# A change to a kernel

A Trainium2 kernel in Tile. Each change is traced through the code before it is run; then its result is given, and at the end why.

## The inputs

From the reference program:

~~~python
D_MODEL = 1024
BATCH = 1
SEQ = 1024
DEPTH = 1
DEC_BATCH = 1
DEC_SEQ = 32
PAST_LEN = 256
CHUNK = 64
GLA_HEADS = 4
GLA_DK = 64
GLA_DV = 128
GLA_LR = 16
GLA_GATE_TAU = 16.0
GDN_HEADS = 4
GDN_DK = 128
GDN_DV = 128
CONV_W = 4
GLA_QK = GLA_HEADS * GLA_DK
GLA_V = GLA_HEADS * GLA_DV
GDN_QK = GDN_HEADS * GDN_DK
GDN_V = GDN_HEADS * GDN_DV
GDN_QKV = 2 * GDN_QK + GDN_V
D_MIX = GLA_V + GDN_V
IN_SIZES = (GLA_QK, GLA_QK, GLA_V, GLA_LR, GLA_V, GDN_QKV, GDN_HEADS, GDN_HEADS, GDN_V)
N_IN = GLA_QK * 2 + GLA_V * 2 + GLA_LR + GDN_QKV + 2 * GDN_HEADS + GDN_V
PEER_HEADS = 8
PEER_QDIM = 256
PEER_HALF = PEER_QDIM // 2
N_KEYS = 128
N_EXPERTS = N_KEYS * N_KEYS
PEER_TOPK = 16
PEER_BLOCK = 256
NORM_EPS = 1e-6
kernel_name = "hymba_gla_gdn_peer_stream_step"
_drawn_inputs = setup_inputs
def setup_inputs(seed: int = 0) -> dict:
    key = jax.random.key(seed)
    ks = jax.random.split(key, 24)
    f32 = jnp.float32
    nrm = lambda k, shape, scale: jax.random.normal(k, shape, f32) * scale
    dt = jnp.exp(jax.random.uniform(ks[12], (DEPTH, GDN_HEADS), f32, math.log(1e-3), math.log(1e-1)))
    return {
        "x_prompt": nrm(ks[0], (BATCH, SEQ, D_MODEL), 1.0),
        "x_sample": nrm(ks[1], (DEC_BATCH, DEC_SEQ, D_MODEL), 1.0),
        "state_gla": nrm(ks[2], (DEPTH, DEC_BATCH, GLA_HEADS, GLA_DK, GLA_DV), 0.1),
        "state_gdn": nrm(ks[3], (DEPTH, DEC_BATCH, GDN_HEADS, GDN_DK, GDN_DV), 0.1),
        "state_gdn_conv": nrm(ks[4], (DEPTH, DEC_BATCH, CONV_W - 1, GDN_QKV), 1.0),
        "norm_mix_w": 1.0 + nrm(ks[5], (DEPTH, D_MODEL), 0.02),
        "w_in": nrm(ks[6], (DEPTH, D_MODEL, N_IN), D_MODEL ** -0.5),
        "gla_w_gk2": nrm(ks[7], (DEPTH, GLA_LR, GLA_QK), GLA_LR ** -0.5),
        "gla_b_gk": nrm(ks[8], (DEPTH, GLA_QK), 0.1),
        "gla_norm_w": 1.0 + nrm(ks[9], (DEPTH, GLA_DV), 0.02),
        "gdn_conv_w": nrm(ks[10], (DEPTH, CONV_W, GDN_QKV), CONV_W ** -0.5),
        "gdn_a_log": jnp.log(jax.random.uniform(ks[11], (DEPTH, GDN_HEADS), f32, 1.0, 16.0)),
        "gdn_dt_bias": jnp.log(jnp.expm1(dt)),
        "gdn_norm_w": 1.0 + nrm(ks[13], (DEPTH, GDN_DV), 0.02),
        "w_out": nrm(ks[14], (DEPTH, D_MIX, D_MODEL), D_MIX ** -0.5),
        "norm_ffn_w": 1.0 + nrm(ks[15], (DEPTH, D_MODEL), 0.02),
        "peer_wq": nrm(ks[16], (DEPTH, D_MODEL, PEER_HEADS * PEER_QDIM), D_MODEL ** -0.5),
        "peer_k1": nrm(ks[17], (DEPTH, PEER_HEADS, N_KEYS, PEER_HALF), PEER_HALF ** -0.5),
        "peer_k2": nrm(ks[18], (DEPTH, PEER_HEADS, N_KEYS, PEER_HALF), PEER_HALF ** -0.5),
        "peer_u": nrm(ks[19], (DEPTH, N_EXPERTS, D_MODEL), D_MODEL ** -0.5),
        "peer_v": nrm(ks[20], (DEPTH, N_EXPERTS, D_MODEL), D_MODEL ** -0.5),
        "norm_final_w": 1.0 + nrm(ks[21], (D_MODEL,), 0.02),
    }
def setup_inputs(seed=0):
    import zlib
    import numpy as np
    out = dict(_drawn_inputs(seed))
    spreads = {}
    factors = {'gla_norm_w': 6.87,
     'gdn_norm_w': 7.304,
     'norm_ffn_w': 8.0,
     'peer_wq': 4.343,
     'peer_k1': 4.385,
     'peer_k2': 4.439,
     'peer_u': 4.698,
     'peer_v': 4.214,
     'norm_final_w': 2.745}
    for name, (base, spread) in spreads.items():
        noise = np.random.default_rng([zlib.crc32(name.encode()), seed]).standard_normal(out[name].shape)
        drawn = base * np.exp(spread * noise) if base else spread * noise
        out[name] = __import__('jax').numpy.asarray(drawn.astype(out[name].dtype))
    for name, factor in factors.items():
        out[name] = (out[name] * factor).astype(out[name].dtype)
    return out
~~~

## The kernel

This version passes the check below. Parts that the changes do not touch are left out, as marked.

~~~python
from contextlib import ExitStack, nullcontext
from itertools import chain
import numpy as np
import concourse.bass as bass
import concourse.tile as tile
from concourse import mybir
from concourse._compat import with_exitstack
from concourse.masks import make_identity
F32 = mybir.dt.float32
F32R = mybir.dt.float32r
I32 = mybir.dt.int32
U8 = mybir.dt.uint8
U16 = mybir.dt.uint16
# ... lines 14 to 17 left out
P = 128
D = 1024
KB = D // P
SEQ = 1024
DEC = 32
NT = SEQ // P
# ... lines 24 to 26 left out
NCAND = 50
LENS = [16, 8, 5, 4, 3, 2, 2, 2]
OFFS = [0, 16, 24, 29, 33, 36, 38, 40, 42, 43, 44, 45, 46, 47, 48, 49]
PROJ = [[0, 1, "S"], [2, 3, 4], [5, 6, 7]]
GROUPS = [[0], [1, "S"], [2, 3], [4, 5], [6, 7]]
DENSE = [2, 3, 4, 5]
CB = 4
OB = 2
# ... lines 35 to 40 stand in the diff
WB = 2
UB = 3
VB = 5
NG = NT + 1 - len(DENSE)
WDB = 3
# ... lines 46 to 50 left out
def bc(ap, shape):
    return ap.to_broadcast(shape)
@with_exitstack
def layer_kernel(ctx: ExitStack, tc: tile.TileContext, A: dict):
    nc = tc.nc
    mm = nc.tensor.matmul
    const = ctx.enter_context(tc.tile_pool(name="const", bufs=1))
# ... lines 58 to 63 stand in the diff
    mc = mctx.enter_context(tc.tile_pool(name="mc", bufs=1))
    mx = mctx.enter_context(tc.tile_pool(name="mx", bufs=1))
    nbank = [0]
    def bank(name, stream=None):
        if stream is None:
            nbank[0] += 1
            stream = ("rt", "gla", "rt", "gla", "gdA", "gdB")[nbank[0] % 6]
        return psum.tile([P, 512], F32, name=name, tag=stream, bufs=1 if stream in ("gdA", "gdB") else 2)
# ... lines 72 to 80 left out
    tri = mc.tile([P, P], F32, name="tri")
    nc.gpsimd.memset(tri, 1.0)
    nc.gpsimd.affine_select(out=tri, in_=tri, pattern=[[1, P]], base=0, channel_multiplier=-1,
                            compare_op=ALU.is_ge, fill=0.0)
    stc = mc.tile([P, P], F32, name="stc")
    nc.gpsimd.memset(stc, 1.0)
    nc.gpsimd.affine_select(out=stc, in_=stc, pattern=[[-1, P]], base=-1, channel_multiplier=1,
                            compare_op=ALU.is_ge, fill=0.0)
    iota128 = const.tile([P, P], F32, name="iota128")
    nc.gpsimd.iota(iota128, pattern=[[1, P]], base=0, channel_multiplier=0,
# ... lines 91 to 95 left out
    nc.vector.tensor_scalar(noffs, offs, -1.0, 1.0, op0=ALU.mult, op1=ALU.add)
# ... lines 97 to 100 left out
    def ntok(t):
        return DEC if t == "S" else P
    xres, h2d, xdram = {}, {}, {}
    MD = sum(ntok(t) for t in DENSE)
    dcol = {t: i * P for i, t in enumerate(DENSE)}
    h2Td = dram.tile([P, KB, MD], F32, name="h2Td")
    where, d_sm, d_qk, d_cv, d_tm = {}, [], [], [], []
    for g, ts in enumerate(PROJ):
        for i, t in enumerate(ts):
            where[t] = g, i
        n = i * P + ntok(t)
        d_sm.append(dram.tile([64, n], F32, name=f"d_sm{g}"))
        d_qk.append(dram.tile([P, 4, n], F32, name=f"d_qk{g}"))
# ... lines 114 to 123 stand in the diff
            junk = gp.tile([P, D], F32, name="rs_junk", tag="vg", bufs=VB)
        nc.scalar.activation(junk[:n], x, AF.Square, accum_out=ss[:n])
        return inverse_rms(ss, n, pool)
    def inverse_rms(ss, n, pool):
        r = pool.tile([P, 1], F32, name="rs_r", bufs=3)
        nc.scalar.activation(r[:n], ss[:n], AF.Ln, bias=eps[:n], scale=1.0 / D)
        nc.scalar.activation(r[:n], r[:n], AF.Exp, scale=-0.5)
        return r
    def transpose_rows(dst, off, src, n, halves=(0, 1), stream=None):
        for half in halves:
            p = bank("ptr", stream)
# ... lines 135 to 151 left out
    for g, ts in enumerate(PROJ):
        aA.append(mc.tile([P, len(ts), 4], F32, name=f"aA{g}"))
        egA.append(mc.tile([P, len(ts), 12], F32, name=f"egA{g}"))
        nrA.append(mc.tile([P, len(ts), 20], F32, name=f"nrA{g}"))
# ... lines 156 to 159 left out
    def frame_gates(g, p1, smT, dtb, nexa):
        ni = len(PROJ[g])
        a, eg = aA[g], egA[g]
        sm = p1.tile([P, ni, 8], F32, name="sm")
        if len(pieces(g)) > 1:
            nc.vector.memset(sm, 0.0)
        p = bank("psm", "rt")
        for i0, i1, n in pieces(g):
# ... lines 168 to 171 left out
        S3 = [P, ni, 4]
        x = p1.tile(S3, F32, name="gx")
# ... lines 174 to 192 left out
    def frame_norms(g, p1, ss, ib):
        ni = len(PROJ[g])
        nr = nrA[g]
        for i0, i1, n in pieces(g):
            nc.vector.tensor_scalar(ss[:n, i0:i1], ss[:n, i0:i1], EPS, None, op0=ALU.add)
        ln = p1.tile([P, ni, 8], F32, name="lnn")
        nc.scalar.activation(ln, ss, AF.Ln)
        nc.scalar.activation(nr[:, :, 0:4], ln[:, :, 0:4], AF.Exp, scale=-0.5)
        nc.scalar.activation(nr[:, :, 8:12], ln[:, :, 4:8], AF.Exp, scale=0.5)
        nc.vector.tensor_scalar(nr[:, :, 0:4], nr[:, :, 0:4], 128 ** -0.5, None, op0=ALU.mult)
        nc.vector.tensor_tensor(nr[:, :, 4:8], nr[:, :, 0:4], nr[:, :, 0:4], op=ALU.mult)
        nc.vector.tensor_tensor(ib, ib, ss[:, :, 4:8], op=ALU.mult)
        nc.vector.reciprocal(nr[:, :, 12:16], ib)
        nc.vector.tensor_scalar(nr[:, :, 16:20], nr[:, :, 12:16], -1.0, None, op0=ALU.mult)
    pk = {}
    def project(g):
        tiles = PROJ[g]
        ni = len(tiles)
        N = (ni - 1) * P + ntok(tiles[-1])
        first, last = g == 0, g == len(PROJ) - 1
        sample = tiles[-1] == "S"
        streams = ("pv", "pv", "gla", "gla", "rt", "gdA", "gdB") if first else ("pv",)
        turn = [0]
        def pbank(name):
            turn[0] += 1
            return bank(name, streams[turn[0] % len(streams)])
        xin = []
        for t in tiles:
            x = rt.tile([P, D], F32, name="x", tag="xr", bufs=2)
            nc.sync.dma_start(x[:ntok(t)], A["xs"] if t == "S" else A["xp"][t * P:(t + 1) * P, :])
            xin.append(x)
            if t == tiles[0]:
                nmix = rt.tile([P, D], F32, name="nmix", tag="wqb", bufs=4)
                nc.sync.dma_start(nmix, bass.AP(tensor=A["nmix"].tensor, offset=A["nmix"].offset, ap=[[0, P], [1, D]]))
        hh = p1.tile([P, KB, 3 * P], F32R, name="hh")
        hl = p1.tile([P, KB, 3 * P], F32R, name="hl")
        def chunk(src):
            w = rt.tile(list(src.shape), F32, name="w", tag="wqb", bufs=4)
            nc.sync.dma_start(w, src)
            wh = p1.tile(list(src.shape), F32R, name="wh", tag="wh", bufs=WB)
            wl = p1.tile(list(src.shape), F32R, name="wl", tag="wl", bufs=WB)
            return split(wh, wl, w)
# ... lines 235 to 242 stand in the diff
            for half in range(2):
                p = pbank("ptr")
                for j in range(4):
                    b = (half * 4 + j) * P
                    nc.tensor.transpose(p[:, j * P:j * P + n], x[:n, b:b + P], ident[:n, :n])
                ks = slice(half * 4, half * 4 + 4)
                split(hh[:, ks, i * P:i * P + n], hl[:, ks, i * P:i * P + n],
                      p.rearrange("p (j t) -> p j t", j=4)[:, :, :n])
            yield None
        def by_channel(src):
            p = pbank("pcm")
            for kh in range(2):
                w = chunk(src[kh])
                for a, b in ((w[0], hh), (w[0], hl), (w[1], hh)):
                    for k in range(4):
                        mm(p[:, :N], a[:, k], b[:, kh * 4 + k, :N], start=b is hh and a is w[0] and kh + k == 0,
                           stop=a is w[1] and kh * 4 + k == KB - 1)
            return p
        def row_tile():
            return p1.tile([P, 3 * P], F32, name="row", bufs=2)
        if first:
            cw = pk["cw"] = p1.tile([P, 12, 4], F32, name="cw")
            nc.sync.dma_start(cw, A["convw"])
            pk["gw"] = p1.tile([P, 2, P], F32, name="gw")
# ... lines 267 to 269 left out
            pk["hist"] = p1.tile([P, 12, 3], F32, name="hist")
            nc.vector.memset(pk["hist"], 0.0)
            pk["tails"] = p1.tile([P, 12, 3], F32, name="tails")
            nc.sync.dma_start(pk["tails"], A["sconv"])
            pk["dtb"] = row_bcast("dtb", A["dtb"], 4, p1)
            nexa = pk["nexa"] = row_bcast("nexa", A["alog"], 4, p1)
            nc.scalar.activation(nexa, nexa, AF.Exp)
            nc.vector.tensor_scalar(nexa, nexa, -1.0, None, op0=ALU.mult)
# ... lines 278 to 282 left out
        ib = frame_gates(g, p1, row, pk["dtb"], pk["nexa"])
        yield None
        ss = p1.tile([P, ni, 8], F32, name="ssn")
# ... lines 286 to 298 left out
        for u in range(16):
# ... lines 300 to 311 left out
            ci = p1.tile([P, 3 * P + 3], F32, name="ci", bufs=1)
# ... lines 313 to 334 left out
        for u in range(6):
            c, hf = divmod(u, 2)
            acc = [pbank("ptm") for _ in range((ni + 1) // 2)]
# ... lines 338 to 368 left out
    def inputs(t):
# ... lines 370 to 378 left out
        mixT[t] = rt.tile([P, KB, n], F32, name="mixT", tag="mixS" if t == "S" else "mixT", bufs=1 if t == "S" else 3)
        return gdn_free(t, cv), gla(t, qk, sml[:33])
    def by_token(t, c):
        n = ntok(t)
        g, c0 = where[t][0], where[t][1] * P
        x = mx.tile([P, 512], F32, name=f"tm{c}", tag="tm", bufs=TM)
        nc.sync.dma_start(x[:n], d_tm[g][c, c0:c0 + n, :])
        return x
    def mtile(t, shape, name, tag=None, bufs=1):
        if t != "S":
            return mx.tile(shape, F32, name=name, tag=tag or name, bufs=bufs)
        tag = "s_" + (f"{tag}_{int(np.prod(shape[1:]))}" if tag in ("w1k", "w2k") else name)
        return sp.tile(shape, F32, name=name, tag=tag, bufs=SB.get(tag, 1))
    def out_proj(tiles):
        for t in tiles:
            xres[t] = rt.tile([P, D], F32, name="xr", bufs=2)
            nc.sync.dma_start(xres[t][:ntok(t)], A["xs"] if t == "S" else A["xp"][t * P:(t + 1) * P, :])
        for half in range(8):
            w = rt.tile([P, KB, P], F32, name="wch", tag="wqb", bufs=4)
            nc.sync.dma_start(w, A["wout"][half])
            for t in tiles:
                n = ntok(t)
                p = bank("pwo", "rt")
                for kb in range(KB):
                    mm(p[:n, :P], mixT[t][:, kb, :], w[:, kb, :], start=(kb == 0), stop=(kb == KB - 1))
                xs = xres[t][:n, half * P:(half + 1) * P]
                nc.vector.tensor_tensor(xs, xs, p[:n, :P], op=ALU.add)
            yield None
        for t in tiles:
            n = ntok(t)
            xdram[t] = dram.tile([n, D], F32, name=f"xd_{t}")
            nc.sync.dma_start(xdram[t], xres[t][:n])
    def route(tiles):
        offs = {}
        N = 0
        for t in tiles:
            offs[t] = N
            N += ntok(t)
# ... lines 417 to 435 stand in the diff
            p = bank("pq", "rt")
            for kb in range(KB):
                mm(p[:, :N], w[:, kb, :], h2T[:, kb, :], start=(kb == 0), stop=(kb == KB - 1))
            qb = rt.tile([P, N], F32, name="qb", bufs=2)
            nc.scalar.copy(qb, p[:, :N])
            ps = bank("psc", "rt")
            for i, t in enumerate(tiles):
                n = ntok(t)
                mm(ps[:n, i * P:(i + 1) * P], qb[:, offs[t]:offs[t] + n], w[:, KB, :], start=True, stop=True)
            for i, t in enumerate(tiles):
# ... lines 446 to 452 stand in the diff
                nc.vector.max(vt[t][:n, b, 8:16], sc2[:n])
                nc.vector.max_index(it[t][:n, b, 8:16], vt[t][:n, b, 8:16], sc2[:n])
            yield None
            if tiles == GROUPS[0] and (b + 1) % (16 // SP0) == 0:
                h = (b + 1) // 2
                yield from select(tiles[0], vt[tiles[0]], it[tiles[0]], h - 8 // SP0, h)
        if tiles != GROUPS[0]:
            chosen.extend((t, vt[t], it[t]) for t in tiles)
    def routing(tiles):
        yield from out_proj(tiles)
        yield from route(tiles)
    def gla(t, qk, glrT):
        n = ntok(t)
        st = "rt" if t == "S" else "gla"
        gv, g1 = by_token(t, 0), by_token(t, 1)
        if t == "S":
            S = mtile(t, [P, 2, P], "s1_S", tag="w1k", bufs=8)
            nc.sync.dma_start(S, A["sgla"].rearrange("(c two) d e -> (two d) c e", two=2))
        else:
            S = S1["P"]
        px = bank("pgx", st)
# ... lines 474 to 477 left out
        nc.vector.scalar_tensor_tensor(la[:n], xg[:n], -1.0, xg[:n], op0=ALU.mult, op1=ALU.min)
# ... lines 479 to 481 left out
        pg = bank("pgc", st)
# ... lines 483 to 489 left out
        nc.vector.tensor_tensor(qe, qk[:, 0:2], eG, op=ALU.mult)
        pr = bank("pgr", st)
# ... lines 492 to 501 left out
        for lv in range(-1, n.bit_length() - 1):
            if lv < 0:
                qh, kh = qk[:, 0:2], qk[:, 2:4]
            else:
# ... lines 506 to 515 left out
                for c in range(2):
                    nc.vector.tensor_tensor(out=qh[:, c].rearrange("p (b x) -> p b x", x=s),
                                            in0=qk[:, c].rearrange("p (b x) -> p b x", x=2 * s)[:, :, s:],
                                            in1=E4[:, c, :, s:], op=ALU.mult)
                nc.vector.tensor_tensor(kh, qk[:, 2:4], E, op=ALU.mult)
            pa = [bank("pga0", st), bank("pga1", st)]
            w = n if lv < 0 else n // 2
# ... lines 523 to 525 left out
            for h in range(4):
                src = pa[h % 2][:n, (h // 2) * w:(h // 2 + 1) * w]
                dst, msk = att[:n, h, :], lmu[:n, (lv if lv >= 0 else 7), :n]
                if lv >= 0:
# ... lines 530 to 534 left out
        po = [bank("pgo0", st), bank("pgo1", st)]
# ... lines 536 to 543 left out
        pS = bank("pgs", st)
# ... lines 545 to 548 left out
        for c in range(2):
            nc.vector.scalar_tensor_tensor(S[:, c, :], S[:, c, :], eG[:, c, n - 1:n], pS[:, c * P:(c + 1) * P],
                                           op0=ALU.mult, op1=ALU.add)
        if t == "S":
            nc.sync.dma_start(A["o_gla_s"].rearrange("(c two) d e -> (two d) c e", two=2), S)
        transpose_rows(mixT[t], 0, mix, n, halves=[0], stream=st)
    def head_norm(n, o, rq, gate, mix=None):
        which = "A" if rq is None else "B"
# ... lines 557 to 563 stand in the diff
            nc.vector.tensor_tensor(ss[:n], ss[:n], rq[:n, 4:8], op=ALU.mult)
        nc.scalar.activation(ss[:n], ss[:n], AF.Ln, bias=eps[:n], scale=1.0 / 128)
        nc.scalar.activation(ss[:n], ss[:n], AF.Exp, scale=-0.5)
        if rq is not None:
            nc.vector.tensor_tensor(ss[:n], ss[:n], rq[:n, 0:4], op=ALU.mult)
        for h in range(4):
            nc.vector.scalar_tensor_tensor(mix[:n, h * P:(h + 1) * P], o[h],
                                           ss[:n, h:h + 1], gate[:n, h * P:(h + 1) * P],
                                           op0=ALU.mult, op1=ALU.mult)
        return mix
    def gdn_free(t, cv):
        n = ntok(t)
# ... lines 576 to 581 left out
        pd = bank("pdd", st)
# ... lines 583 to 586 left out
        nc.vector.tensor_tensor(out=dec[:n], in0=dec[:n], in1=bc(tri[:n, None, :n], [n, 4, n]), op=ALU.mult)
        yield None
        pc = bank("pdc", st)
# ... lines 590 to 593 left out
        for h in range(4):
            nc.vector.scalar_tensor_tensor(LT[:n, h, :], pc[:n, h * n:(h + 1) * n], br2[:n, h:h + 1],
                                           dec[:n, h, :], op0=ALU.mult, op1=ALU.mult)
        yield None
        pq = bank("pdq", st)
# ... lines 599 to 601 left out
        nc.vector.tensor_tensor(QK[:n], pq[:n, :4 * n].rearrange("p (h t) -> p h t", h=4), dec[:n], op=ALU.mult)
        def v3(p):
            return p[:n, :4 * n].rearrange("p (h t) -> p h t", h=4)
        X = mtile(t, [P, 4, n], "X", tag="w2k", bufs=W2)
        XT = mtile(t, [P, 4, n], "XT", tag="w2k", bufs=W2)
        idb = bc(ident[:n, None, :n], [n, 4, n])
        nlv = n.bit_length() - 1
        for lv in range(nlv):
            if lv == 0:
                ML = mtile(t, [P, 4, n], "ML", tag="w2k", bufs=W2)
                nc.vector.tensor_tensor(ML[:n], LT[:n], bc(lm0[:n, None, :n], [n, 4, n]), op=ALU.mult)
                nc.vector.tensor_tensor(XT[:n], idb, ML[:n], op=ALU.subtract)
                p = bank("pi0", st)
                for h in range(4):
                    nc.tensor.transpose(p[:n, h * n:(h + 1) * n], ML[:n, h, :], ident[:n, :n])
                nc.vector.tensor_tensor(X[:n], idb, v3(p), op=ALU.subtract)
                yield None
                continue
            s = 1 << lv
            p1 = bank("pi1", st)
# ... lines 622 to 628 stand in the diff
                xv = x[:n].rearrange("p h (b x) -> p (h b) x", x=2 * s)[:, :, half * s:(half + 1) * s]
                nc.vector.tensor_tensor(xv, xv, p[:n, :2 * n].rearrange("p (c x) -> p c x", x=s), op=ALU.subtract)
            yield None
            w = n // 2
            p23 = bank("pi2", st)
            p3, p2 = p23[:, :2 * n], p23[:, 2 * n:4 * n]
            if lv < nlv - 1:
                for h in range(4):
                    mm(p3[:n, h * w:(h + 1) * w], XT[:n, h, :], blk(T1[:n, h, :], 0), start=True, stop=True)
            for h in range(4):
                mm(p2[:n, h * w:(h + 1) * w], T1[:n, h, :], blk(XT[:n, h, :], 1), start=True, stop=True)
            if lv < nlv - 1:
# ... lines 641 to 644 left out
    def gdn_state(t):
        n = ntok(t)
        if t == "S":
            S = mx.tile([P, 4, P], F32, name="s2_S", tag="w2k", bufs=W2)
            nc.sync.dma_start(S, A["sgdn"].rearrange("h d e -> d h e"))
        else:
            S = S2["P"]
# ... lines 652 to 655 left out
        pk = bank("pdk", "gdB")
        for h in range(4):
            nc.tensor.transpose(pk[:n, h * P:(h + 1) * P], cv[:, 4 + h, :], ident)
        kt = mx.tile(H4, F32, name="kt", tag="w2k", bufs=W2)
        nc.scalar.copy(kt[:n], pk[:n].rearrange("p (h d) -> p h d", h=4))
        yield None
        pv = bank("pdv", "gdB")
        for h in range(4):
            nc.tensor.transpose(pv[:n, h * P:(h + 1) * P], cv[:, 8 + h, :], ident)
        vy = mx.tile(H4, F32, name="vy", tag="w2k", bufs=W2)
        nc.vector.tensor_tensor(vy[:n], pv[:n].rearrange("p (h d) -> p h d", h=4),
                                bc(nr[:n, 8:12, None], [n, 4, P]), op=ALU.mult)
        yield None
        p = bank("pks", "gdB")
# ... lines 670 to 672 left out
        for h in range(4):
            nc.vector.scalar_tensor_tensor(ry[:n, h, :], p[:n, h * P:(h + 1) * P], eg[:n, h:h + 1], vy[:n, h, :],
                                           op0=ALU.mult, op1=ALU.subtract)
        yield None
        py = bank("py", "gdB")
        for h in range(4):
            mm(py[:n, h * P:(h + 1) * P], XT[:n, h, :], ry[:n, h, :], start=True, stop=True)
        z = mx.tile(H4, F32, name="z", tag="w2k", bufs=W2)
        nc.vector.tensor_tensor(z[:n], py[:n].rearrange("p (h d) -> p h d", h=4), bc(nbr2[:n, :, None], [n, 4, P]),
                                op=ALU.mult)
        zd = mx.tile(H4, F32, name="zd", tag="w2k", bufs=W2)
        nc.vector.tensor_tensor(out=zd[:n], in0=z[:n], in1=bc(eg[:n, 4:8, None], [n, 4, P]), op=ALU.mult)
        yield None
        p = bank("pqs", "gdB")
        for h in range(4):
            mm(p[:n, h * P:(h + 1) * P], cv[:, h, :], S[:, h, :], start=True, stop=True)
        o = mx.tile([P, 512], F32, name="od", tag="w2k", bufs=W2)
        o3 = o.rearrange("p (h d) -> p h d", h=4)
        nc.vector.tensor_tensor(o3[:n], p[:n].rearrange("p (h d) -> p h d", h=4), bc(eg[:n, 0:4, None], [n, 4, P]),
                                op=ALU.mult)
        yield None
        p = bank("pqz", "gdB")
        for h in range(4):
            mm(p[:n, h * P:(h + 1) * P], QK[:n, h, :], z[:n, h, :], start=True, stop=True)
        nc.vector.tensor_tensor(o[:n], o[:n], p[:n], op=ALU.add)
        yield None
        p = bank("pds", "gdB")
        for h in range(4):
            mm(p[:, h * P:(h + 1) * P], kt[:n, h, :], zd[:n, h, :], start=True, stop=True)
        for h in range(4):
            nc.vector.scalar_tensor_tensor(S[:, h, :], S[:, h, :], eg[:, 8 + h:9 + h], p[:, h * P:(h + 1) * P],
                                           op0=ALU.mult, op1=ALU.add)
# ... lines 705 to 707 left out
        head_norm(n, [o[:n, h * P:(h + 1) * P] for h in range(4)], nr, g2, o)
        yield None
        transpose_rows(mixT[t], 0, o, n, halves=[1], stream="gdB")
    def select(t, vt, it, h0=0, h1=8):
        n, H = ntok(t), h1 - h0
# ... lines 713 to 729 stand in the diff
            nc.vector.max(scv[:n, h, 8:16], ca2[:n])
            nc.vector.max_index(pos[:n, h, 8:16], scv[:n, h, 8:16], ca2[:n])
# ... lines 732 to 752 stand in the diff
            if q < 8:
                nc.vector.copy_predicated(base, M4[:, q - 1], bc(offs[:n, q - 1:q, None], S3))
# ... lines 755 to 766 stand in the diff
        nc.scalar.copy(i2, T[:, :, :, 0])
        if t not in DENSE:
            row_numbers(t, hs)
# ... lines 770 to 785 stand in the diff
    def mark_end():
        running[0] = False
        yield None
# ... lines 789 to 795 stand in the diff
        for i, x in enumerate((ff[:n, 0, :], ff[:n, 1, :], gate[:n])):
            nc.tensor.transpose(p[:, i * n:(i + 1) * n], x, ident[:n, :n])
        fw = gx.tile([P, 3, P], F32, name="gmf")
        nc.scalar.copy(fw[:, :, :n], p[:, :3 * n].rearrange("p (a t) -> p a t", a=3))
        f1, f2, gT = [fw[:, i, :] for i in range(3)]
        for ch in range(n // GT):
            st = gx.tile([P, P, GT], F32, name="gst", bufs=2)
            for q in range(GT // 4):
                t0 = ch * GT + q * 4
                Aq = gx.tile([P, 4, P], F32, name="gA", tag="gab", bufs=6)
                Bq = gx.tile([P, 4, P], F32, name="gB", tag="gab", bufs=6)
                nc.vector.tensor_tensor(Bq, bc(iota128[:, None, :], [P, 4, P]), bc(f2[:, t0:t0 + 4, None], [P, 4, P]),
                                        op=ALU.is_equal)
                nc.vector.tensor_tensor(Aq, bc(iota128[:, None, :], [P, 4, P]), bc(f1[:, t0:t0 + 4, None], [P, 4, P]),
# ... lines 810 to 812 left out
                pm = bank("pgm", ("gla", "gdA", "gla", "gdB")[q % 4])
# ... lines 814 to 819 left out
    def dense_in():
        M = MD
        hl = dn.tile([P, KB, M], F32R, name="hl")
        hh = dn.tile([P, KB, M], F32R, name="hh")
        hp = []
        for kb in range(KB):
            hx = dn.tile([P, M], F32, name="hx", tag="w", bufs=3)
# ... lines 827 to 833 stand in the diff
            G = dv.tile([P, M // GT, CB, GT], F32, name="G", bufs=2)
            if j > 0:
                nc.sync.dma_start(G, gd[:, j].rearrange("p c (b f) -> p c b f", b=CB))
            ws, vs = [], []
            for b in range(CB):
                blk = j * CB + b
                ux = dv.tile([P, KB, P], F32, name="ux", tag="vx", bufs=4)
                (nc.scalar if blk < 1 else nc.sync).dma_start(ux, A["ut"][blk])
                uh = dv.tile([P, KB, P], F32R, name="uh", bufs=2)
                ul = dv.tile([P, KB, P], F32R, name="ul", bufs=2)
                with tc.high_priority() if blk < 1 else nullcontext():
                    u = split(uh, ul, ux)
                w = dn.tile([P, M], F32, name="w", bufs=3)
                pD = bank("pD", "rt")
                for kb in range(KB):
                    mm3(pD, (u[0][:, kb, :], u[1][:, kb, :]), hp[kb], kb == 0, kb == KB - 1)
# ... lines 850 to 855 left out
                nc.vector.tensor_tensor(w3, w3, G[:, :, b, :], op=ALU.mult)
                wh = dv.tile([P, M], F32R, name="wh", bufs=CB)
                wl = dv.tile([P, M], F32R, name="wl", bufs=CB)
                ws.append(split(wh, wl, w))
                vx = dv.tile([P, D], F32, name="vx", tag="vx", bufs=4)
                nc.sync.dma_start(vx, vrows[blk])
# ... lines 862 to 879 stand in the diff
            final_norm(a, dv, nf)
            nc.sync.dma_start(A["yp"][t * P:(t + 1) * P, :], a)
    def load_nfin(dst):
        nc.sync.dma_start(dst, bass.AP(tensor=A["nfin"].tensor, offset=A["nfin"].offset, ap=[[0, P], [1, D]]))
    def final_norm(x, pool, nf):
        r = rms_scale(x, P, pool)
        nc.vector.scalar_tensor_tensor(x, x, r, nf, op0=ALU.mult, op1=ALU.mult)
    def idx_of(ap):
# ... lines 888 to 894 stand in the diff
    def prepare_rows(t):
        _, _, gate, ef, ei = picked[t]
        n = ntok(t)
        eiT = gs.tile([P, P], I32, name="eiT", bufs=NG)
        pe = bank("pe", "rt")
        nc.tensor.transpose(pe[:, :n], ef[:n], ident[:n, :n])
        nc.vector.tensor_copy(eiT[:, :n], pe[:, :n])
        if t == "S":
            ei, gate = spread(ei, "eiS", I32), spread(gate, "gateS", F32)
        return ei, eiT, gate
    def spread(x, name, dtype):
        y = gs.tile([P, DEC], dtype, name=name)
# ... lines 907 to 909 left out
    def u_phase(t, ei, eiT, gate):
        act = gs.tile([P, P], F32, name="act", bufs=2)
        h2 = ge.tile([P, D], F32, name="h2", bufs=1)
        slots = DEC if t == "S" else P
        if t == "S":
            for c in range(4):
                nc.sync.dma_start(h2[c * DEC:(c + 1) * DEC], h2d[t])
        else:
            nc.sync.dma_start(h2, h2d[t])
        yield None
        for k in range(slots):
            e = t == 0 or k % 4 < 3
            g = (ge if e else gp).tile([P, D], F32, name="ug", bufs=UB if e else 1)
            nc.gpsimd.indirect_dma_start(out=g, out_offset=None, in_=A["u"], in_offset=idx_of(ei[:, k:k + 1]))
            nc.vector.scalar_tensor_tensor(g, g, 1.0, h2, op0=ALU.mult, op1=ALU.mult,
                                           accum_out=act[:, k:k + 1])
            yield None
        with tc.high_priority():
            nc.scalar.activation(act[:, :slots], act[:, :slots], AF.Gelu_apprx_tanh)
            if t in EARLY:
                mixer_tables()
            nc.vector.tensor_tensor(act[:, :slots], act[:, :slots], gate[:, :slots], op=ALU.mult)
            wT = gs.tile([P, P], F32, name="wT", bufs=2)
            pw = bank("pw", "pv")
            if t == "S":
                for c in range(4):
                    cs = slice(c * DEC, (c + 1) * DEC)
                    mm(pw[cs, :DEC], act[:, :DEC], ident[:, cs], start=True, stop=True, tile_position=(0, c * DEC))
            else:
                nc.tensor.transpose(pw[:, :P], act, ident)
            nc.scalar.copy(wT[:, :ntok(t)], pw[:, :ntok(t)])
        ready[t] = eiT, wT
    def v_phase(t, more):
        eiT, wT = ready[t]
        pv = [bank("pv0", "pv"), bank("pv1", "pv")]
# ... lines 945 to 947 left out
            wd = gp.tile([P, 4, 32], F32, name="wd", bufs=WDB)
# ... lines 949 to 969 left out
        x = gp.tile([P, D], F32, name="xf", tag="vg", bufs=VB)
        if t == "S":
            nc.gpsimd.memset(x, 0.0)
            for c in range(4):
                nc.sync.dma_start(x[c * 32:c * 32 + ns], xdram[t][c * ns:(c + 1) * ns])
        else:
            nc.sync.dma_start(x, xdram[t])
        for half in range(2):
            cs = slice(half * 512, (half + 1) * 512)
            nc.vector.tensor_tensor(x[:, cs], x[:, cs], pv[half], op=ALU.add)
        nf = gp.tile([P, D], F32, name="nf", tag="vg", bufs=VB)
# ... lines 981 to 987 left out
    def urgent(gen):
        while True:
# ... lines 990 to 993 left out
    def some(gen, n, pace=1):
        while n is None or n > 0:
            for _ in range(pace):
                if next(gen, 0) == 0:
                    return
            n = n and n - 1
            yield None
    def values(t, more):
        return urgent(v_phase(t, more))
    def weave(*gens):
        gens = [g for g in gens if g is not None]
        while gens:
            for g in list(gens):
                if next(g, 0) == 0:
                    gens.remove(g)
    ready = {}
    p1ctx = ExitStack()
    p1 = p1ctx.enter_context(tc.tile_pool(name="p1", bufs=1))
# ... lines 1012 to 1020 stand in the diff
        s = 1 << i
        nb = P // (2 * s)
        lm = lm0 if i == 0 else lmw
        nc.gpsimd.memset(lm, 1.0)
# ... lines 1025 to 1033 stand in the diff
                                        compare_op=ALU.is_ge, fill=0.0)
        nc.vector.tensor_copy(lmu[:, i, :], lm)
    nc.vector.tensor_copy(lmu[:, 7, :], ident)
    gk2 = mc.tile([33, 256], F32, name="gk2")
    nc.vector.memset(gk2, 0.0)
    nc.sync.dma_start(gk2[:16], A["gk2"])
    nc.sync.dma_start(gk2[32:33], A["bgk"])
    S1, S2 = {}, {}
    S1["P"] = mc.tile([P, 2, P], F32, name="s1_P")
    S2["P"] = mc.tile([P, 4, P], F32, name="s2_P")
# ... lines 1044 to 1049 stand in the diff
    for g, ks in COMING.items():
        for k in ks[1:]:
            coming[k] = coming[ks[0]]
    for k in range(NT + 1):
        parts = [selecting(), some(behind, BGN[k])]
        if k in coming:
            last = coming[k] is not coming.get(k + 1)
            parts.append(some(coming[k], None if last else 13, 1 if not last else CP))
        if k:
            parts.append(gdn_state(k - 1) if k != 2 else chain(gdn_state(1), gdn_state("S")))
# ... lines 1060 to 1065 left out
        weave(*parts)
        if k == 2:
            spctx.close()
            ge = ctx.enter_context(tc.tile_pool(name="ge", bufs=1, side="right", reuse_waits="tile"))
        if k in coming and last and k + 1 not in coming:
            p1ctx.close()
            gp = ctx.enter_context(tc.tile_pool(name="gp", bufs=1, side="right", reuse_waits="tile"))
        for g in GROUPS:
            if k and max(t for t in g if t != "S") == k - 1:
                if g is GROUPS[0]:
                    with tc.high_priority():
                        weave(routing(g))
                        weave(selecting())
                else:
                    behind = chain(behind, routing(g))
    nc.sync.dma_start(A["o_gla_p"].rearrange("(c two) d e -> (two d) c e", two=2), S1["P"])
    nc.sync.dma_start(A["o_gdn_p"].rearrange("h d e -> d h e"), S2["P"])
    mctx.close()
    gx = rctx.enter_context(tc.tile_pool(name="gx", bufs=1, reuse_waits="tile"))
    dn = ctx.enter_context(tc.tile_pool(name="dn", bufs=1, side="right", reuse_waits="tile"))
    running = [True]
# ... lines 1087 to 1096 stand in the diff
        prev = t
    weave(values(prev, True))
OUTS = dict(yp=(SEQ, D), ys=(DEC, D), o_gla_p=(4, 64, 128), o_gdn_p=(4, 128, 128), o_conv_p=(128, 12, 3),
            o_gla_s=(4, 64, 128), o_gdn_s=(4, 128, 128), o_conv_s=(128, 12, 3))
def prepare(x_prompt, x_sample, state_gla, state_gdn, state_gdn_conv, norm_mix_w, w_in, gla_w_gk2, gla_b_gk,
# ... lines 1102 to 1105 left out
    gq, gk, gv, glr, gg, dqkv, da, db, dz = [w[:, a:b] for a, b in zip(edges[:-1], edges[1:])]
    def rows(m):
        return m.reshape(KB, P, m.shape[1]).transpose(1, 0, 2)
    wc = np.concatenate([gq, gk, dqkv, gv, gg, dz], 1)
    wsm = np.zeros((D, P), w.dtype)
    wsm[:, 0:16], wsm[:, 36:40], wsm[:, 40:44] = glr, da, db
    def parts(m, k):
        return rows(m).reshape(P, KB // k, k, m.shape[1]).transpose(1, 0, 2, 3)
# ... lines 1114 to 1119 left out
    return dict(
# ... lines 1121 to 1123 left out
        nmix=np.asarray(norm_mix_w), nffn=np.asarray(norm_ffn_w), nfin=np.asarray(norm_final_w)[None],
# ... lines 1125 to 1128 left out
        wout=np.stack([rows(wo[:, i:i + P]) for i in range(0, D, P)]),
        wq=np.stack([np.concatenate([rows(wqm[:, b * P:(b + 1) * P]), k12[:, b:b + 1]], 1) for b in range(16)]),
        ut=np.asarray(peer_u)[0].reshape(P, P, KB, P).transpose(1, 3, 2, 0),
        u=np.asarray(peer_u)[0], v=np.asarray(peer_v)[0])
def kernel(**inputs):
# ... lines 1134 to 1137 left out
    for name, a in prepare(**inputs).items():
        a = np.ascontiguousarray(a)
        arrays[name] = a
        A[name] = nc.dram_tensor(name, a.shape, mybir.dt.from_np(a.dtype), kind="ExternalInput").ap()
    for name, shape in OUTS.items():
        A[name] = nc.dram_tensor(name, shape, F32, kind="ExternalOutput").ap()
# ... lines 1144 to 1150 left out
~~~

## The check

Each version is built for the chip and then run in the instruction-level simulator with its race detector on. The run must end, and the outputs must be finite and agree with the reference within bounds. A version can fail by a data race, a semaphore race, a deadlock, NaN or inf, wrong values, a read of memory that it has not written, or a refusal by the build. The simulator fills memory that was never written with NaN and refuses most reads of bytes that still belong to an earlier tile. Tile gives a tile its slot at its first write; tiles of one tag take their slots in the order in which the code first writes them, while other ready work may be reordered; a deadlock over slots is found when the kernel is built. The race detector takes semaphore waits and drains, with what follows from them, as order. Queue order serves between TensorE's matmuls and transposes, except in the row-tile case below; on another engine it does not order a compute instruction's write after an earlier compute instruction's read, whatever the distance. It also counts as data races, when nothing orders them, two engines on one PSUM bank and 32-partition quadrant, reads included; two matmuls from different row tiles of one tiling mode into one bank and quadrant; and two Pool instructions in which different Q7 cores both read or both write the same 16 partitions, the cores being counted from each operand's start partition. A wait on an engine's compute instruction covers its earlier compute instructions. Most reads of SBUF or PSUM bytes last written under another tensor's name are refused, padding included.

## Change 1, to the kernel above

~~~diff
--- before.py
+++ after.py
@@ -35,6 +35,7 @@
 SB = {"s_w2k_128": 9, "s_w1k_256": 4, "s_w1k_64": 6, "s_qh": 2}
 COMING = {1: [0, 1], 2: [2, 3]}
 CP = 2
+LATE = 6
 BGN = [0, 0, 14, 14, 14, 14, 14, 14, 14]
 GORD = [2, 3, 4, 5]
 GN = 2
@@ -58,6 +59,7 @@
     dram = ctx.enter_context(tc.tile_pool(name="dram", bufs=1, space=bass.MemoryType.DRAM))
     psum = ctx.enter_context(tc.tile_pool(name="psum", bufs=1, space=bass.MemoryType.PSUM))
     gs = ctx.enter_context(tc.tile_pool(name="gs", bufs=1, side="right"))
+    sl = ctx.enter_context(tc.tile_pool(name="sl", bufs=1))
     rctx = ExitStack()
     rt = rctx.enter_context(tc.tile_pool(name="rt", bufs=1))
     mctx = ExitStack()
@@ -114,10 +116,11 @@
         d_cv.append(dram.tile([P, 12, n], F32, name=f"d_cv{g}"))
         d_tm.append(dram.tile([3, n, 512], F32, name=f"d_tm{g}"))
     gd = dram.tile([P, P // CB, MD // GT, CB * GT], F32, name="gd")
-    def rms_scale(x, n, pool):
+    def rms_scale(x, n, pool, junk=None):
         ss = pool.tile([P, 1], F32, name="rs_ss", bufs=3)
         if pool.name == "rt":
-            junk = rt.tile([P, D], BF16, name="rs_junk", tag="T")
+            junk = junk.bitcast(BF16)[:, :, 0:P]
+            x = x.rearrange("p (k c) -> p k c", k=KB)
         elif pool.name == "dv":
             junk = dn.tile([P, D], BF16, name="rs_junk", tag="w", bufs=3)
         else:
@@ -235,8 +238,8 @@
         for i, t in enumerate(tiles):
             n, x = ntok(t), xin[i]
             ss = p1.tile([P, 1], F32, name="ss", bufs=2)
-            junk = rt.tile([P, D], BF16, name="rs_junk", tag="T")
-            nc.scalar.activation(junk[:n], x[:n], AF.Square, accum_out=ss[:n])
+            junk = hl[:, :, i * P:(i + 1) * P].bitcast(BF16)[:, :, 0:P]
+            nc.scalar.activation(junk[:n], x[:n].rearrange("p (k c) -> p k c", k=KB), AF.Square, accum_out=ss[:n])
             nc.scalar.activation(ss[:n], ss[:n], AF.Ln, bias=eps[:n], scale=1.0 / D)
             nc.scalar.activation(ss[:n], ss[:n], AF.Exp, scale=-0.5)
             nc.vector.scalar_tensor_tensor(x[:n], x[:n], ss[:n], nmix[:n], op0=ALU.mult, op1=ALU.mult)
@@ -417,19 +420,21 @@
         h2T = rt.tile([P, KB, N], F32, name="h2T", bufs=1)
         nffn = rt.tile([P, D], F32, name="nffn", tag="wqb", bufs=4)
         nc.sync.dma_start(nffn, bass.AP(tensor=A["nffn"].tensor, offset=A["nffn"].offset, ap=[[0, P], [1, D]]))
+        r = {t: rms_scale(xres[t][:ntok(t)], ntok(t), rt, h2T) for t in tiles}
         for t in tiles:
             n = ntok(t)
-            r = rms_scale(xres[t][:n], n, rt)
             h2 = xres[t]
-            nc.vector.scalar_tensor_tensor(h2[:n], h2[:n], r[:n], nffn[:n], op0=ALU.mult, op1=ALU.mult)
+            nc.vector.scalar_tensor_tensor(h2[:n], h2[:n], r[t][:n], nffn[:n], op0=ALU.mult, op1=ALU.mult)
             transpose_rows(h2T, offs[t], h2, n, stream="rt")
             if t in DENSE:
                 nc.sync.dma_start(h2Td[:, :, dcol[t]:dcol[t] + n], h2T[:, :, offs[t]:offs[t] + n])
             else:
                 h2d[t] = dram.tile([n, D], F32, name=f"h2d_{t}")
                 nc.sync.dma_start(h2d[t], h2[:n])
-        vt = {t: rt.tile([P, 16, 16], F32, name="vt", bufs=2) for t in tiles}
-        it = {t: rt.tile([P, 16, 16], U16, name="it", bufs=2) for t in tiles}
+        for t in tiles:
+            c1[t] = sl.tile([P, D], F32, name="c1", bufs=2)
+        vt = {t: c1[t][:, 0:256].rearrange("p (b k) -> p b k", b=16) for t in tiles}
+        it = {t: c1[t][:, 256:384].bitcast(U16).rearrange("p (b k) -> p b k", b=16) for t in tiles}
         for b in range(16):
             w = rt.tile([P, KB + 1, P], F32, name="wqb", tag="wqb", bufs=4)
             nc.sync.dma_start(w, A["wq"][b])
@@ -446,7 +451,7 @@
                 n = ntok(t)
                 sc = rt.tile([P, P], F32, name="sc", bufs=2)
                 nc.scalar.copy(sc[:n], ps[:n, i * P:(i + 1) * P])
-                sc2 = rt.tile([P, P], F32, name="sc2", bufs=2)
+                sc2 = rt.tile([P, P], F32, name="sc2")
                 nc.vector.max(vt[t][:n, b, 0:8], sc[:n])
                 nc.vector.max_index(it[t][:n, b, 0:8], vt[t][:n, b, 0:8], sc[:n])
                 nc.vector.match_replace(sc2[:n], vt[t][:n, b, 0:8], sc[:n], NEG)
@@ -557,7 +562,7 @@
         if mix is None:
             mix = mx.tile([P, 512], F32, name="mix")
         ss = mx.tile([P, 4], F32, name="hn_ss" + which, bufs=1)
-        junk = mx.tile([P, P], F32, name="hn_junk" + which)
+        junk = mx.tile([P, P], BF16, name="hn_junk")
         for h in range(4):
             nc.scalar.activation(junk[:n], o[h], AF.Square, accum_out=ss[:n, h:h + 1])
         if rq is not None:
@@ -622,7 +627,7 @@
             for h in range(4):
                 mm(p1[:n, h * n:(h + 1) * n], LT[:n, h, :], X[:n, h, :], start=True, stop=True)
             T1 = mtile(t, [P, 4, n], "T1", tag="w2k", bufs=W2)
-            nc.vector.tensor_tensor(T1[:n], v3(p1), bc(lmt[:n, lv, None, :n], [n, 4, n]), op=ALU.mult)
+            nc.vector.tensor_tensor(T1[:n], v3(p1), bc(lmt[:n, lv - 1, None, :n], [n, 4, n]), op=ALU.mult)
             def blk(x, half):
                 return x.rearrange("p (b x) -> p b x", x=2 * s)[:, :, half * s:(half + 1) * s]
             def upd(x, p, half):
@@ -713,17 +718,23 @@
         hs = slice(h0, h1)
         v4 = vt.rearrange("p (h two) k -> p h two k", two=2)[:n, hs]
         i4 = it.rearrange("p (h two) k -> p h two k", two=2)[:n, hs]
-        ca = rt.tile([P, 8, NCAND], F32, name="ca")
+        ca = c1[t][:, 384:784].rearrange("p (h c) -> p h c", h=8)
+        if h0 == 0:
+            c2[t], c3[t] = sl.tile([P, D], F32, name="c2"), sl.tile([P, D], F32, name="c3")
+        def part(x, o, w, dt=F32):
+            x = x[:, o:o + w]
+            return x if dt == F32 else x.bitcast(dt)
+        def slots(x, o, dt=F32):
+            return part(x, o, P if dt == F32 else P // 2, dt).rearrange("p (h k) -> p h k", h=8)
         for q in range(8):
             ln, of = LENS[q], OFFS[q]
             nc.vector.tensor_tensor(ca[:n, :H, of:of + ln], bc(v4[:, :, 0, q:q + 1], [n, H, ln]),
                                     v4[:, :, 1, 0:ln], op=ALU.add)
         nc.vector.tensor_tensor(ca[:n, :H, 42:50], v4[:, :, 0, 8:16], bc(v4[:, :, 1, 0:1], [n, H, 8]), op=ALU.add)
-        scv = rt.tile([P, 8, 16], F32, name="scv")
-        pos = rt.tile([P, 8, 16], U16, name="pos")
+        scv, pos = slots(c1[t], 784), slots(c3[t], 256, U16)
         yield None
         for h in range(H):
-            ca2 = rt.tile([P, NCAND], F32, name="ca2", bufs=2)
+            ca2 = part(c3[t], 640 + h % 2 * NCAND, NCAND)
             nc.vector.max(scv[:n, h, 0:8], ca[:n, h, :])
             nc.vector.max_index(pos[:n, h, 0:8], scv[:n, h, 0:8], ca[:n, h, :])
             nc.vector.match_replace(ca2[:n], scv[:n, h, 0:8], ca[:n, h, :], NEG)
@@ -732,21 +743,22 @@
             if h % 2:
                 yield None
         sc = scv[:n, :H]
-        posf = rt.tile([P, 8, 16], F32, name="posf")[:n, :H]
+        posf = slots(c3[t], 0)[:n, :H]
         nc.vector.tensor_copy(posf, pos[:n, :H])
         S3 = [n, H, 16]
-        M = rt.tile([P, 15, P], U8, name="M")[:n, :, :H * 16]
+        M = part(c2[t], 0, 480, U8).rearrange("p (q k) -> p q k", q=15)[:n, :, :H * 16]
         for q in range(15):
             nc.scalar.activation(M[:, q, :], posf.rearrange("p h k -> p (h k)"), AF.Relu, bias=noffs[:n, q:q + 1])
         M4 = M.rearrange("p q (h k) -> p q h k", h=H)
         yield None
         if h0 == 0:
             pool = rt if t in DENSE else gs
-            picked[t] = [rt.tile([P, P], U16, name="i1", bufs=len(DENSE)), rt.tile([P, P], U16, name="i2", bufs=len(DENSE)),
+            picked[t] = [rt.tile([P, P], U16, name="i1", bufs=len(DENSE)) if t in DENSE else part(c3[t], 512, 64, U16),
+                         rt.tile([P, P], U16, name="i2", bufs=len(DENSE)) if t in DENSE else part(c3[t], 576, 64, U16),
                          pool.tile([P, P], F32, name="gate", bufs=len(DENSE) if t in DENSE else NG)]
         i1, i2, g3 = [x.rearrange("p (h k) -> p h k", h=8)[:n, hs] for x in picked[t][:3]]
         nc.scalar.copy(i1, bc(i4[:, :, 0, 0:1], S3))
-        base = rt.tile([P, 8, 16], F32, name="base")[:n, :H]
+        base = slots(c3[t], 128)[:n, :H]
         nc.vector.memset(base, 0.0)
         for q in range(1, 16):
             nc.vector.copy_predicated(i1, M4[:, q - 1], bc(i4[:, :, 0, q:q + 1], S3))
@@ -755,12 +767,12 @@
             if q % 4 == 0:
                 yield None
         nc.vector.tensor_tensor(base, posf, base, op=ALU.subtract)
-        q2 = rt.tile([P, 8, 16], U16, name="q2")[:n, :H]
+        q2 = slots(c3[t], 320, U16)[:n, :H]
         nc.vector.scalar_tensor_tensor(q2, posf, float(OFFS[8]), base, op0=ALU.is_lt, op1=ALU.mult)
-        T = rt.tile([P, 8, 16, 8], U16, name="T")[:n, :H]
+        T = part(c2[t], 480, 512, U16).rearrange("p (h k w) -> p h k w", h=8, k=16)[:n, :H]
         nc.scalar.copy(T, bc(i4[:, :, 1, None, 0:8], [n, H, 16, 8]))
         for w in (8, 4, 2, 1):
-            bit = rt.tile([P, 8, 16], U16, name="bit", bufs=2)[:n, :H]
+            bit = slots(c3[t], 384 if w in (8, 2) else 448, U16)[:n, :H]
             nc.vector.tensor_scalar(bit, q2, w, None, op0=ALU.bitwise_and)
             nc.vector.copy_predicated(T[:, :, :, 0:w], bc(bit[:, :, :, None], [n, H, 16, w]),
                                       bc(i4[:, :, 1, None, 8:16], [n, H, 16, 8]) if w == 8 else T[:, :, :, w:2 * w])
@@ -770,16 +782,20 @@
         yield None
         nc.vector.tensor_tensor(g3, sc, bc(sc[:, :, 0:1], S3), op=ALU.subtract)
         nc.scalar.activation(g3, g3, AF.Exp)
-        gsum = rt.tile([P, 8], F32, name="gsum")[:n, :H]
+        gsum = part(c3[t], 740, 8)[:n, :H]
         nc.vector.tensor_reduce(out=gsum, in_=g3, axis=AX.X, op=ALU.add)
         nc.vector.reciprocal(gsum, gsum)
-        nc.vector.tensor_tensor(g3, g3, bc(gsum[:, :, None], S3), op=ALU.mult)
-        yield None
-        if h1 == 8:
-            sel[t] = picked[t] if t in DENSE else prepare_rows(t)
+        chose[0] = nc.vector.tensor_tensor(g3, g3, bc(gsum[:, :, None], S3), op=ALU.mult)
+        yield None
+        if h1 == 8 and t in DENSE:
+            sel[t] = picked[t]
+        elif h1 == 8 and t not in GROUPS[-1]:
+            sel[t] = prepare_rows(t)
     def selecting(wait=False):
-        while chosen or (wait and running[0]):
-            if chosen:
+        def ahead():
+            return chosen and chosen[0][0] not in GROUPS[-1]
+        while ahead() or (wait and running[0]):
+            if ahead():
                 yield from select(*chosen.pop(0))
             else:
                 yield None
@@ -789,7 +805,7 @@
     def gate_matrix(t):
         i1, i2, gate = sel[t]
         n = ntok(t)
-        ff = gx.tile([P, 2, P], F32, name="ff")
+        ff = gx.tile([P, 4, P], F32, name="ff", tag="gab", bufs=6)
         nc.scalar.copy(ff[:n, 0, :], i1[:n])
         nc.scalar.copy(ff[:n, 1, :], i2[:n])
         p = bank("pgt", "gla")
@@ -827,7 +843,7 @@
             nc.sync.dma_start(hx, h2Td[:, kb, :])
             hp.append(split(hh[:, kb, :], hl[:, kb, :], hx))
         return hp
-    def dense(hp):
+    def dense(hp, late):
         M = MD
         vrows = A["v"].rearrange("(a b) d -> b a d", b=P)
         for j in range(P // CB):
@@ -862,18 +878,27 @@
                 vh = dv.tile([P, D], F32R, name="vh", bufs=CB)
                 vl = dv.tile([P, D], F32R, name="vl", bufs=CB)
                 vs.append(split(vh, vl, vx))
+                if j == 0:
+                    weave(some(late, LATE))
             if j == 0:
-                acc = [dv.tile([P, D], F32, name=f"acc{t}") for t in DENSE]
-                for t, a in zip(DENSE, acc):
-                    nc.sync.dma_start(a, xdram[t])
+                weave(late)
+                for t in GROUPS[-1]:
+                    sel[t] = prepare_rows(t)
+                acc = [sl.tile([P, D], F32, name="acc", tag=tag, bufs=bufs)
+                       for tag, bufs in (("c1", 2), ("c1", 2), ("c2", 1), ("c3", 1))]
             for ti in range(len(DENSE)):
+                before = acc[ti]
+                if j == 0:
+                    before = dv.tile([P, D], F32, name="xd", tag="vx", bufs=4)
+                    nc.sync.dma_start(before, xdram[DENSE[ti]])
                 for half in range(2):
                     p = bank("pV", ("gla", ("gdA", "gdB")[ti % 2])[half])
                     cs = slice(half * 512, (half + 1) * 512)
                     ts_ = slice(ti * P, (ti + 1) * P)
                     for b in range(CB):
                         mm3(p, [x[:, ts_] for x in ws[b]], [x[:, cs] for x in vs[b]], b == 0, b == CB - 1)
-                    nc.vector.tensor_tensor(acc[ti][:, cs], acc[ti][:, cs], p, op=ALU.add)
+                    with tc.issue_after(chose[0].ins) if j == 0 else nullcontext():
+                        nc.vector.tensor_tensor(acc[ti][:, cs], before[:, cs], p, op=ALU.add)
         nf = dv.tile([P, D], F32, name="nfD", tag="vx", bufs=4)
         load_nfin(nf)
         for t, a in zip(DENSE, acc):
@@ -888,7 +913,7 @@
         return bass.IndirectOffsetOnAxis(ap=ap, axis=0)
     def row_numbers(t, hs):
         if hs.start == 0:
-            picked[t] += [rt.tile([P, P], F32, name="ef"), gs.tile([P, P], I32, name="ei", bufs=NG)]
+            picked[t] += [c1[t][:, 0:P], gs.tile([P, P], I32, name="ei", bufs=NG)]
         i1, i2, _, ef, ei = [x[:ntok(t), hs.start * 16:hs.stop * 16] for x in picked[t]]
         nc.vector.scalar_tensor_tensor(ef, i1, 128.0, i2, op0=ALU.mult, op1=ALU.add)
         nc.vector.tensor_copy(ei, ef)
@@ -1012,9 +1037,9 @@
     spctx = ExitStack()
     sp = spctx.enter_context(tc.tile_pool(name="sp", bufs=1, side="right"))
     weave(project(0))
-    lmt = mc.tile([P, 7, P], BF16, name="lmt")
-    lm0 = mc.tile([P, P], F32, name="lm0")
-    lmw = mc.tile([P, P], F32, name="lmw", tag="eps2")
+    lmt = mc.tile([P, 6, P], BF16, name="lmt")
+    lm0 = mc.tile([P, P], BF16, name="lm0")
+    lmw = p1.tile([P, 3 * P + 3], F32, name="lmw", tag="ci", bufs=1)[:, :P]
     lmu = mc.tile([P, 8, P], U8, name="lmu")
     nc.gpsimd.memset(lmt, 1.0)
     for i in range(7):
@@ -1025,9 +1050,9 @@
         for dst, pats in ((lm, (([[-2 * s, nb], [0, 2], [0, s]], 0, 1),
                                 ([[2 * s, nb], [0, 2], [0, s]], s - 1, -1),
                                 ([[0, nb], [1, 2], [0, s]], -1, 0))),
-                          (lmt[:, i, :], (([[-2 * s, nb], [0, 2], [0, s]], -s, 1),
+                          (lmt[:, max(i - 1, 0), :], (([[-2 * s, nb], [0, 2], [0, s]], -s, 1),
                                           ([[2 * s, nb], [0, 2], [0, s]], 2 * s - 1, -1),
-                                          ([[0, nb], [-1, 2], [0, s]], 0, 0)))):
+                                          ([[0, nb], [-1, 2], [0, s]], 0, 0))))[:2 if i else 1]:
             v = dst.rearrange("p (n h s) -> p n h s", n=nb, h=2)
             for pat, base, cm in pats:
                 nc.gpsimd.affine_select(out=v, in_=v, pattern=pat, base=base, channel_multiplier=cm,
@@ -1044,6 +1069,7 @@
     nc.gpsimd.memset(S1["P"], 0.0)
     nc.gpsimd.memset(S2["P"], 0.0)
     sel, picked, mixT = {}, {}, {}
+    c1, c2, c3, chose = {}, {}, {}, [None]
     gdn_pending = {}
     behind, chosen = iter(()), []
     coming = {k: project(g) for g, ks in COMING.items() for k in ks[:1]}
@@ -1087,10 +1113,11 @@
     gms = chain(*(gate_matrix(t) for t in GORD[:GN]))
     weave(selecting(True), chain(behind, mark_end()), gms)
     weave(selecting(), chain(gms, *(gate_matrix(t) for t in GORD[GN:])))
+    late = chain(*(select(*c) for c in chosen))
     hp = dense_in()
     rctx.close()
     dv = ctx.enter_context(tc.tile_pool(name="dv", bufs=1, reuse_waits="tile"))
-    dense(hp)
+    dense(hp, late)
     prev = None
     for t in [t for g in GROUPS for t in g if t not in DENSE]:
         weave(values(prev, False) if prev is not None else None, u_phase(t, *sel[t]))
~~~

### Trace

1. Hunks in order.
   - `LATE = 6`.
   - New left pool `sl` (bufs=1), opened before `rt`.
   - `rms_scale` for `rt`: junk becomes a BF16 view of `h2T`.
   - `project`: junk becomes a BF16 view of `hl`.
   - `route`: `r` for all tiles first; `vt`/`it` become views of `c1[t]`, `sl` tag `c1`, bufs=2; `sc2` bufs 2 to 1.
   - `head_norm`: one BF16 `hn_junk`.
   - `lmt` loses level 0; index `lv - 1`.
   - `select`: scratch carved from `c1`, `c2`, `c3`; `chose`; group [6,7] deferred.
   - `gate_matrix`: `ff` into tag `gab`.
   - `dense`: runs `late`; `acc` takes the `sl` tags; `xd` on tag `vx`.
   - `row_numbers`: `ef` becomes `c1[t][:, 0:P]`.
   - `lm0` BF16, `lmw` on tag `ci`, mask loop sliced.

2. `rms_scale`. Does the junk destroy transposed data? Every `r` is now made before the first `transpose_rows(h2T, ...)`, and the transposes rewrite all N columns. N=128 gives 256 BF16 per row, of which 0:128 are used; x viewed as [n,8,128] matches. `rs_r` has 3 buffers for at most 2 live tiles. Closed.

3. `project` junk in `hl`. Tile i uses words i*128..i*128+63 of each k row; `split(hh[...], hl[:, ks, i * P:i * P + n], ...)` rewrites the columns later read. For "S" (n=32) the junk reaches 64 words but only 32 columns are read (`:N`). No stale word enters a matmul.

4. Masks. The outer tuple is sliced `[:2 if i else 1]`: i=0 fills only `lm0`; i=1 fills `lmt[:,0]`; i=6 fills `lmt[:,5]`. Reads use lv-1 for lv=1..6, that is 0..5, since lv=0 continues before T1. 0/1 are exact in BF16. `lmw` reads only its written first P columns, and the next `ci` tile waits for its slot.

5. Layouts in words. c1: vt 0-255, it 256-383 (256 U16), ca 384-783, scv 784-911. c2: M 0-479 (1920 bytes = 15*128), T 480-991 (1024 U16). c3: posf 0, base 128, pos 256, q2 320, bit 384/448, i1 512, i2 576, ca2 640-739, gsum 740-747. No overlap. Does `ef` at 0-127 clobber live `vt`? For tile 0 in parts, ef covers 16*h0..16*h1, which is b in h0..h1-1, all consumed by the `ca` sums of this or an earlier part. Values stand.

6. Lifetime of `c1`. Earlier, `vt` and `it` were freed by Vector and Scalar reads inside `select`. Now `ef` lives in `c1[t]` and its last reader is `nc.tensor.transpose(pe[:, :n], ef[:n], ...)` in `prepare_rows`, into `bank("pe", "rt")`. So for a tile outside `DENSE` the `c1` slot is freed only after a bank of tag "rt" (bufs 2) is obtained. Can the order of "rt" tiles block that?

7. Trace timing. routing([1,"S"]) joins `behind` after k=2. It has 8 yields in `out_proj` and 16 in `route`. k=3 takes 14 steps (8 + b0..b5); k=4 takes b6..b15 and the end, where `chosen.extend` runs. At k=4 `selecting()` met an empty `chosen` in its first round and ended. So select(1) and select("S") are traced at k=5. routing([2,3]) joined after k=4, so it runs in the same k=5 weave.

8. Rounds of k=5, with `selecting()` before `behind`. A select of 8 heads yields 1 (after ca) + 4 (h odd) + 1 (after M) + 3 (q=4,8,12) + 1 + 1 = 11 times. pe(1) is therefore traced in round 12, pe("S") in round 23. behind: rounds 1-8 are `out_proj`; round 9 traces route b=0, round 10 b=1, round 11 b=2, and so on to b=5 in round 14, where `some(behind, 14)` stops.

9. "rt" order in the code is thus pq/psc b0, b1, b2, then pe(1), then pq/psc b3, b4, b5, then pe("S"). Tiles of a tag are first written in that order.

10. `c1` by hand. Two slots: c1[0] took one; c1[1] the other; c1["S"] the first after tile 0. c1[2] and c1[3] are first written by `nc.vector.max(vt[t][:n, b, 0:8], sc[:n])` at b=0, and together need both c1[1] and c1["S"] released, hence pe(1) and pe("S").

11. The waits at b=0: `sc` (bufs=2) is copied for tiles 2 and 3, freeing psc b0. The maxes wait for `c1`. At b=1, pq goes through `qb` and is freed; psc b1 is written, but its copies need `sc` slots held by the waiting maxes. psc b1 keeps one bank. At b=2, pq takes the other bank and frees it; psc b2 takes it and is stuck too. Both "rt" banks are held.

12. pe(1) then needs a bank, whose release needs an `sc` slot, which needs the max into c1[2] or c1[3], which needs c1[1] or c1["S"] released, which needs pe(1) or pe("S"). The cycle is closed.

13. Does a miscounted yield rescue it? Were pe(1) placed earlier, c1[2] would proceed, but c1[3] still needs c1["S"], and pe("S") comes about eleven rounds later, after b5. With sc(3,b0) held, and the next `sc2` tile due to its `match_replace` by tag order, sc(2,b1) is not released either, so psc b1 cannot drain both its copies; psc b2 blocks as well, and pq b3 finds no bank ahead of pe("S"). Reordering other ready work does not help, since the tag order is fixed. In the earlier code `ef` was its own `rt` tile, so `vt` did not wait on PSUM. The left-out lines 1060-1065 add parts after those printed; they are not seen to alter these two generators.

14. Remaining places. `late` after `rctx.close()`: select(6), select(7) use no `rt` tile, since the `i1`/`i2` conditionals choose `part(c3...)` and `gate` is in `gs`. `weave(some(late, LATE))` four times, then `weave(late)`, exhausts it before `prepare_rows`. `acc` at j=0 is written whole in both halves from `xd`. `ff` fits a `gab` slot and is released by its transposes. `hn_junk` BF16 keeps an F32 `accum_out`. Space: about 16 KiB in `sl` against some 14 KiB freed from `rt` and `mc` in the mixing phase; the total cannot be formed.

15. Weighing: the fault found is the slot cycle among `c1`, `sc` and the "rt" banks while groups [1,"S"] and [2,3] overlap. It follows from code order, so any schedule that keeps tag order should meet it while building. Space is a lesser possibility. The expected result is a deadlock over slots found at build time.

Verdict before the run: it deadlocks (chance of passing: 22 in 100).

### Result

The version deadlocked.

~~~text
DeadlockException: Deadlock detected!
Tile xr_12376 (needed by I-12377, InstDMACopy from kernel.py::398) is waiting for a slot of tag 'xr' (without tag= or offset=, a tile's tag is its name) of pool 'rt' (bufs=2); all of that tag's slots are held by xr_10898, xr_10900.
Tile c1_9645 (needed by I-9666, InstMax from kernel.py::455) is waiting for a slot of tag 'c1' (without tag= or offset=, a tile's tag is its name) of pool 'sl' (bufs=2); all of that tag's slots are held by c1_7481, c1_7482.
Tile sc_9745 (needed by I-9746, InstTensorCopy from kernel.py::453) is waiting for a slot of tag 'sc' (without tag= or offset=, a tile's tag is its name) of pool 'rt' (bufs=2); all of that tag's slots are held by sc_9663, sc_9671.
Tile pe_9840 (needed by I-9841, InstMatmult from kernel.py::925) is waiting for a slot of tag 'rt' of pool 'psum' (bufs=2); all of that tag's slots are held by psc_9742, psc_9800.
Tile wqb_10212 (needed by I-10213, InstDMACopy from kernel.py::440) is waiting for a slot of tag 'wqb' (without tag= or offset=, a tile's tag is its name) of pool 'rt' (bufs=4); all of that tag's slots are held by wqb_10128, wqb_9854, wqb_9920, wqb_9969.
Tile mixT_10886 (needed by I-11763, InstTensorCopy from kernel.py::142) is waiting for a slot of tag 'mixT' (without tag= or offset=, a tile's tag is its name) of pool 'rt' (bufs=3); all of that tag's slots are held by mixT_10127, mixT_8268, mixT_9027.
Tile wd_27075 (needed by I-27076, InstTensorScalarPtr from kernel.py::974) is waiting for a slot of tag 'wd' (without tag= or offset=, a tile's tag is its name) of pool 'gp' (bufs=3); all of that tag's slots are held by wd_26936, wd_26983, wd_27029.
If the tiles on a line above must be live at the same time, raise bufs= for their tag or give some of them another tag.
  line 1171, in kernel: with tile.TileContext(nc, schedule_with_timeline_sim=True) as tc:
~~~

## Why change 1 failed

Another version passed the same check. Against the failing version:

~~~diff
--- before.py
+++ after.py
@@ -238,7 +238,7 @@
         for i, t in enumerate(tiles):
             n, x = ntok(t), xin[i]
             ss = p1.tile([P, 1], F32, name="ss", bufs=2)
-            junk = hl[:, :, i * P:(i + 1) * P].bitcast(BF16)[:, :, 0:P]
+            junk = hl[:, :, i * P:(i + 1) * P]
             nc.scalar.activation(junk[:n], x[:n].rearrange("p (k c) -> p k c", k=KB), AF.Square, accum_out=ss[:n])
             nc.scalar.activation(ss[:n], ss[:n], AF.Ln, bias=eps[:n], scale=1.0 / D)
             nc.scalar.activation(ss[:n], ss[:n], AF.Exp, scale=-0.5)
@@ -921,7 +921,7 @@
         _, _, gate, ef, ei = picked[t]
         n = ntok(t)
         eiT = gs.tile([P, P], I32, name="eiT", bufs=NG)
-        pe = bank("pe", "rt")
+        pe = bank("pe", "rt" if t in GROUPS[-1] else "gla")
         nc.tensor.transpose(pe[:, :n], ef[:n], ident[:n, :n])
         nc.vector.tensor_copy(eiT[:, :n], pe[:, :n])
         if t == "S":
~~~

The rule, from the message and from the code's tag order: a tag's tiles take slots in written order, and a slot returns only after its tile's last use, here a read.

`picked[t] += [c1[t][:, 0:P], ...]` puts `ef` in `c1`, so a slot's last reader becomes the transpose into `bank("pe", "rt")`. Slots c1_7481 and c1_7482 are likely tiles 1 and "S". c1_9645, likely tile 2, is wanted by I-9666, the b=0 max. Unread sc_9663 and sc_9671 then fill `sc`, so sc_9745 cannot copy psc_9742 (b=1). psc_9800 (b=2) holds the other "rt" bank. pe_9840 comes next in that tag and gets none, and without it c1_7481 stays held. The lines for xr, wqb, mixT and wd look downstream.

Before the change, `vt` and `it` were separate `rt` tiles, read last inside `select` on Vector and Scalar; `ef` had its own tile. No score buffer waited for a PSUM bank.

The repair sends `pe` to "gla" for every tile outside `GROUPS[-1]`. The banks that wait on `c1` are no longer the ones it needs, which breaks the cycle: a cure. The other hunk, which writes the junk in `hl` at its own width rather than as BF16, changes no tile or tag that the message names. Tiles 6 and 7 keep "rt", but `prepare_rows` runs for them only in `dense`, after `weave(late)`, when routing is over.

On a chip. The build stops while the instructions are being ordered, so no program exists and nothing reaches a chip.

The trace in hindsight. The cause is the real one. Steps 8 to 12 decided it. Recounted: 11 yields in an eight-head `select` put pe(1) in round 12, behind b=2, which round 11 traces. The ids agree: psc_9742 and psc_9800 precede pe_9840, and wqb_9854 follows it.

The layouts of step 5, the mask indices of step 4 and the roughly 14 KiB of step 14 hold on recount.

Step 13 passed over lines 1060 to 1065, left out, and said so; the message bears it out. Its what-if, pe(1) traced earlier, was not run. Space, the lesser doubt of step 14, was not what stopped this build; the passing version keeps the same carving and fits.

To carry over. When scratch is merged into one longer-lived tile, find the new last reader of each slot and ask whether that reader needs a PSUM bank of a tag whose earlier tiles can drain only once the slot is free. Count the generator's yields to place that bank in its tag's order.
